# A change to a kernel

A Trainium2 kernel in raw Bass. Each change is traced through the code before it is run; then its result is given, and at the end why.

## The inputs

From the reference program:

~~~python
D_MODEL = 1024
BATCH = 1
SEQ = 512
DEPTH = 1
GRID_W = 64
CTX_LEN = 256
SSD_EXPAND = 2
D_INNER = SSD_EXPAND * D_MODEL
SSD_HEADDIM = 64
SSD_HEADS = D_INNER // SSD_HEADDIM
SSD_GROUPS = 4
SSD_STATE = 128
SSD_CONV = 5
SSD_CHUNK = 128
D_BC = SSD_GROUPS * SSD_STATE
D_XBC = D_INNER + 2 * D_BC
POOL_WINDOWS = (2, 4, 8, 16)
POOL_WIDTH = D_MODEL
POOL_GROUPS = len(POOL_WINDOWS)
POOL_GROUP_DIM = POOL_WIDTH // POOL_GROUPS
IN_SPLITS = (D_INNER, D_INNER + D_XBC, D_INNER + D_XBC + 2 * SSD_HEADS,
             D_INNER + D_XBC + 2 * SSD_HEADS + POOL_WIDTH)
IN_COLS = IN_SPLITS[-1] + 2 * D_MODEL
MOE_GROUPS = 4
MOE_EXPERTS_PER_GROUP = 8
MOE_EXPERTS = MOE_GROUPS * MOE_EXPERTS_PER_GROUP
MOE_TOP_K = 2
D_EXPERT = 512
MOE_BLOCK = 256
DEEPNORM_ALPHA = (2.0 * DEPTH) ** 0.25
DEEPNORM_BETA = (8.0 * DEPTH) ** -0.25
NORM_EPS = 1e-5
HEAD_DIM = 64
ATTN_HEADS = 8
ATTN_WIDTH = ATTN_HEADS * HEAD_DIM
ROPE_DIM = HEAD_DIM // 4
ROPE_THETA = 500000.0
HG_HEADS = 4
def setup_inputs(seed=0):
    out = dict(first_inputs(seed))
    for name, value in second_inputs(seed + 1).items():
        if name != "x":
            out[name + "_2"] = value
    return out
def setup_inputs(seed=0):
    import zlib
    import numpy as np
    out = dict(_drawn_inputs(seed))
    spreads = {}
    factors = {'ctx': 3.192,
     'conv_b': 4.468,
     'd_skip': 3.529,
     'b_router_group': 4.961,
     'b_router_expert': 6.749,
     'ffn1_norm_2': 5.463,
     'mix_norm_2': 3.493,
     'q_norm_2': 8.0,
     'k_norm_2': 8.0,
     'hg_out_norm_2': 7.486,
     'ffn2_norm_2': 7.761}
    for name, (base, spread) in spreads.items():
        noise = np.random.default_rng([zlib.crc32(name.encode()), seed]).standard_normal(out[name].shape)
        drawn = base * np.exp(spread * noise) if base else spread * noise
        out[name] = __import__('jax').numpy.asarray(drawn.astype(out[name].dtype))
    for name, factor in factors.items():
        out[name] = (out[name] * factor).astype(out[name].dtype)
    return out
~~~

## The kernel

This version passes the check below. Parts that the changes do not touch are left out, as marked.

~~~python
from contextlib import ExitStack
import numpy as np
import concourse.bass as bass
from concourse import mybir
F32 = mybir.dt.float32
FR = mybir.dt.float32r
I32 = mybir.dt.int32
U32 = mybir.dt.uint32
ALU = mybir.AluOpType
ACT = mybir.ActivationFunctionType
AX = mybir.AxisListType
ALPHA = 2.0 ** 0.25
CAP = 128
NOV = 7
OVB = 3
NBLK = 32 + NOV
NRAW = 4
# ... lines 18 to 54 left out
class Signal:
    def __init__(self, sem, counted, step=1):
        self.sem, self.counted, self.step = sem, counted, step
        self.n, self.at = 0, {}
    def next(self, key=None):
        self.n += self.step
        if key is not None:
            self.at[key] = self.n
        return self.sem, self.step
    def mark(self, key):
        self.at[key] = self.n
    def when(self, key):
        return self.sem, self.counted.get(key, 1)
    def now(self):
        return self.sem, self.n
# ... lines 70 to 72 left out
    def wait_ge(self, sem, value):
        if value > self.passed.get(sem.name, 0):
            self.e.wait_ge(sem, value)
            self.passed[sem.name] = value
# ... lines 77 to 81 left out
    def take(self, pe, key):
        i, signal, done = self.free.pop(0)
        if signal is not None:
            pe.wait_ge(*signal.when(done))
        self.of[key] = i
        return self.banks[i]
    def give(self, key, signal, done):
        self.free.append((self.of[key], signal, done))
# ... lines 90 to 114 left out
        self.slot, self.before, self.half, self.half_before = [], [], [], []
        self.taken, self.done, self.lends, self.backs = {}, {}, [], []
        self.index = {key: n for n, (key, _kind) in enumerate(self.keys)}
        self.raw_free, self.half_free = [(i, None) for i in range(NRAW)], [(i, None) for i in range(NHL)]
        self.split, self.at, self.limit = 0, 0, len(self.keys)
# ... lines 120 to 161 left out
        self.pe_out, self.dve_out, self.act_out = pe_out, dve_out, act_out
# ... lines 163 to 165 left out
        self.n, self.key, self.hi, self.lo = n, key, hi, lo
class Weights:
    def __init__(self, nc, I, source, slots, halves, events, loads, w_hi, w_lo, pe_out):
        self.nc, self.I, self.source, self.slots, self.halves = nc, I, source, slots, halves
        self.loads, self.w_hi, self.w_lo, self.pe_out = loads, w_hi, w_lo, pe_out
        self.events, self.plan = [], Plan(events)
        self.n = self.loaded = self.hi_made = self.lo_made = 0
    def raw(self, slot, shape):
        w = shape[1] * shape[2]
        return self.slots[slot][:, 0:w].rearrange("p (a b) -> p a b", a=shape[1])
    def take(self, pe, *key, kind="split"):
        n = self.n
        self.n += 1
        self.events.append(("take", key, kind))
        slot, half = (self.plan.slot[n], self.plan.half[n]) if self.plan.keys else (0, 0)
        shape = resolve(self.I, key).shape
        w = shape[1] * shape[2]
        if kind == "raw":
            pe.wait_ge(*self.loads[slot].when(n))
            return Tile(n, key, self.raw(slot, shape), None)
        pe.wait_ge(*self.w_lo.when(n))
        return Tile(n, key, *(self.halves[:, half, j, 0:w].rearrange("p (a b) -> p a b", a=shape[1]) for j in range(2)))
    def done(self, tile):
        self.events.append(("done", tile.key, None))
        self.pe_out.mark(("used", tile.n))
# ... lines 191 to 196 left out
        for n, (_key, kind) in enumerate(plan.keys):
# ... lines 198 to 228 left out
    def hi(self, act, *key, taken=False):
        while self.hi_made < self.end(key, taken):
            n = self.hi_made
            self.hi_made += 1
            if self.plan.keys[n][1] == "raw":
                continue
            hi, _lo, raw = self.views(n)
            act.wait_ge(*self.loads[self.plan.slot[n]].when(n))
            if self.plan.half_before[n] is not None:
                act.wait_ge(*self.pe_out.when(("used", self.plan.half_before[n])))
            self.nc.scalar.activation(hi, raw, ACT.Copy).then_inc(*self.w_hi.next(n))
    def lo(self, dve, *key, taken=False):
        while self.lo_made < self.end(key, taken):
# ... lines 242 to 245 left out
            hi, lo, raw = self.views(n)
            dve.wait_ge(*self.w_hi.when(n))
            self.nc.vector.tensor_tensor(lo, raw, hi.bitcast(F32), ALU.subtract).then_inc(*self.w_lo.next(n))
def build(nc, I, outT, counted):
    first = counted is None
# ... lines 251 to 253 left out
    with ctx:
# ... lines 255 to 259 left out
        psum = Banks([ctx.enter_context(nc.psum_tensor(f"bank{i}", [128, 512], F32)) for i in range(8)],
                     counted.get("banks", {}))
        pe, dve, act, pool, sp = (Engine(e) for e in (nc.tensor, nc.vector, nc.scalar, nc.gpsimd, nc.sync))
        pe_out, dve_out, act_out, pool_out = (signal(n) for n in ("pe_out", "dve_out", "act_out", "pool_out"))
# ... lines 264 to 272 left out
        h2_out, tables_in, scattered, result_out = (signal(n, 16) for n in ("h2_out", "tables_in", "scattered", "result_out"))
# ... lines 274 to 277 left out
        at = [0]
# ... lines 279 to 296 left out
        def phase(start):
            cur[0] = start
# ... lines 299 to 304 left out
        raw = place("raw", [128, NRAW, 1024])
# ... lines 306 to 309 left out
        HTh = place("HTh", [128, 8, 512], FR)
        HTl = place("HTl", [128, 8, 512], FR)
        mod = place("mod", [128, 48, 2])
        sm = place("sm", [128, 80])
# ... lines 314 to 316 left out
        eidi = place("eidi", [128, NOV + 1], I32)
        ix = place("ix", [128, 2, NBLK], U32)
        SQ = place("SQ", [128, 512])
        RA = place("RA", [128, 512])
        TMP = [place(f"tmp{i}", [128, 512]) for i in range(6)]
# ... lines 322 to 334 left out
        XT = place("XT", [128, 8, 512])
        W1 = at[0]
# ... lines 337 to 369 left out
        ZB = [SQ2, RA]
        phase(W1)
# ... lines 372 to 375 left out
        phase(W0)
        UU = [[here(f"U{i}{p}", [128, 4, 256], FR) for p in "hl"] for i in range(2)]
        phase(AT)
        YPh = here("YPh", [128, 8, 512], FR)
        YPl = here("YPl", [128, 8, 512], FR)
        DD = [[here(f"D{i}{p}", [128, 2, 512], FR) for p in "hl"] for i in range(2)]
        phase(AT)
# ... lines 383 to 389 stand in the diff
        assert cur[0] <= AT + 8192
        phase(W1)
        XG = [here(f"XG{i}", [128, 1024]) for i in range(2)]
# ... lines 393 to 399 left out
        phase(W1)
        YI = here("YI", [128, 4, 2, 1024])
        YL = here("YL", [128, 4, 1024])
        phase(W1)
        FAh = here("FAh", [128, 11, 512], FR)
        FAl = here("FAl", [128, 11, 512], FR)
        phase(W1)
# ... lines 407 to 444 left out
        lg, g8, gm, m32, lm, vm = rc(4, 36), rc(4, 8), rc(4, 8), rc(4, 32), rc(4, 32), rc(4, 8)
        OH, ohs, ga, ex, wt = rc(4, 2, 32), rc(4, 32), rc(4, 1), rc(4, 2), rc(4, 8)
        cnt, ove, send, sst, t32, eid, rk = rc(32), rc(32), rc(32), rc(32), rc(32), rc(NOV + 1), rc(4, 32)
        X, Y_, Q, R1, BL = rc(4, 2), rc(4, 2), rc(4, 2), rc(4, 2), rc(4, 2)
        PRD = rc(4, 2, 32)
        LE = rc(NOV, 32)
        SBA = rc(8, 128)
        SBB = rc(8, 2, NBLK)
        fl = rc(2, NBLK)
# ... lines 454 to 460 stand in the diff
        rtok = sm[:, 64:72]
        mm, transpose = nc.tensor.matmul, nc.tensor.transpose
# ... lines 463 to 465 left out
        def K(name, w=128, p=128):
            return km[0:p, KM[name]:KM[name] + w]
        def C(name, i, w=1):
            return pc[:, PC[name] + i:PC[name] + i + w]
# ... lines 470 to 475 left out
        def cols(i, n=1):
            return slice(i * 128, (i + n) * 128)
        ring = Weights(nc, I, lambda k: resolve(I, k),
                       [raw[:, i, :] for i in range(NRAW)] + [early[:, i, :] for i in range(NMORE)]
                       + [more[:, i, :] for i in range(NMORE)], HLB, counted.get("tiles", []),
                       w_load + w_early + w_more, w_hi, w_lo, pe_out)
        def prod(bank, parts, start=True, stop=True, ready=None):
            n = len(parts)
            for i, (ah, al, bh, bl) in enumerate(parts):
                if ready:
                    pe.wait_ge(*ready[i])
                mm(bank, ah, bh, start=(start and i == 0), stop=False)
                mm(bank, ah, bl, start=False, stop=False)
                ins = mm(bank, al, bh, start=False, stop=(stop and i == n - 1))
            return ins
        def feature(bank, w, xh, xl, k0=0, n=8, **kw):
# ... lines 492 to 544 left out
        def pe_fill():
            for name in ("wz", "wg"):
                for q in range(16):
                    w = ring.take(pe, name, q)
                    bank = psum.take(pe, (name, q))
                    for half in range(2):
                        ks = range(4 * half, 4 * half + 4)
# ... lines 552 to 570 left out
        def pe_turn(key, srcs, signal, ready=None):
            bank = psum.take(pe, key)
            if ready:
                pe.wait_ge(*ready)
            for j, src in enumerate(srcs):
                ins = transpose(bank[:, cols(j)], src, K("ident"))
            ins.then_inc(*pe_out.next(key))
            psum.give(key, signal, key)
# ... lines 579 to 600 left out
        def pe_scan(gap):
# ... lines 602 to 604 left out
            prod(bank[0:64, :], [(w.hi[:, k, :], w.lo[:, k, :], HTh[:, k, :], HTl[:, k, :]) for k in range(8)],
                 ready=[dve_out.when(("ht", k)) for k in range(8)]).then_inc(*pe_out.next("dt"))
            psum.give("dt", act_out, "dt")
            prod(bank2[0:64, 0:256], [(w.hi[:, k, :], w.lo[:, k, :], HCh[:, k, :], HCl[:, k, :]) for k in range(8)],
                 ready=[dve_out.when(("hc", k)) for k in range(8)]).then_inc(*pe_out.next("dtc"))
# ... lines 610 to 747 left out
        def pe_norm(i):
            bank = psum.take(pe, ("mean", i))
            pe.wait_ge(*dve_out.when(("mean", i)))
            mm(bank[:, :], K("o1024"), SQ[:, :], start=True, stop=True).then_inc(*pe_out.next(("mean", i)))
            squares = pe_statistics(i)
            for j, _s in enumerate(squares):
                if j == 2:
                    psum.give(("mean", i), dve_out, ("centred", i, 7))
            psum.give(("square", i), act_out, ("ln", i))
        def pe_branches(gating):
            pe_out.mark("scan")
            for n in range(2):
                for c in range(8):
                    w = ring.take(pe, "wa", c, 1024 * n)
                    bank = psum.take(pe, ("wa", n, c))
                    feature(bank[:, :], w, YH, YL_, ready=[dve_out.when(("yh", n, k)) for k in range(8)]).then_inc(
# ... lines 764 to 768 left out
                if n == 0:
# ... lines 770 to 772 left out
                    pe.wait_ge(*pool_out.when(("sq", 15)))
                    mm(bank[:, :], K("o2048"), SQ[:, :], start=True, stop=True).then_inc(*pe_out.next("yzsum"))
                    psum.give("yzsum", act_out, ("ln", "yz"))
            for s_ in range(5):
# ... lines 777 to 789 left out
                if s_:
# ... lines 791 to 794 left out
                    for m in range(2):
# ... lines 796 to 798 left out
                        prod(bank[:, :], [(pw.hi[:, kk + k, cols(m)], pw.lo[:, kk + k, cols(m)], D[0][:, k, :],
# ... lines 800 to 803 left out
            for c in range(8):
                w = ring.take(pe, "wb", c)
                bank = psum.take(pe, ("wb", c))
                feature(bank[:, :], w, YPh, YPl, ready=[dve_out.when(("yp", k)) for k in range(8)]).then_inc(
# ... lines 808 to 810 left out
            for c in range(8):
                w = ring.take(pe, "wo", c)
                bank = psum.take(pe, ("wo", c))
                feature(bank[:, :], w, MGh, MGl, ready=[dve_out.when(("mg", k)) for k in range(8)]).then_inc(
# ... lines 815 to 839 stand in the diff
                for j in range(i + 1):
                    mm(bank[:, i * 32:(i + 1) * 32], K("sU") if j == i else K("ones"), ohs[:, j, :],
                       start=(j == 0), stop=(j == i))
            for j in range(4):
# ... lines 844 to 849 stand in the diff
                ins = mm(bank[:, 0:2 * NBLK], SBA[:, n, :], SBB[:, n, :, :].rearrange("p a b -> p (a b)"),
                         start=(n == 0), stop=(n == 7))
            ins.then_inc(*pe_out.next("blocks"))
            psum.give("blocks", dve_out, "fl")
            pe_out.mark("routed")
        def pe_experts(ring, psum, S, blocks):
            def turn_in(j):
                b = blocks[j][0]
                i = j % 2
                for q in range(2):
                    bank = psum.take(pe, ("xg", j, q))
                    pe.wait_ge(*S.gathered[i].when(j))
                    for k in range(4):
                        ins = transpose(bank[:, cols(k)], XG[i][:, cols(4 * q + k)], K("ident"))
# ... lines 864 to 916 left out
        def pe_ffn(name, w1, w3, w2):
            for half in range(2):
# ... lines 919 to 929 left out
                for c in range(8):
# ... lines 931 to 936 left out
                    feature(bank[:, :], w, FAh, FAl, k0=8, n=3, start=False,
                            ready=[dve_out.when(("fa", name, half, f)) for f in range(8, 11)]).then_inc(
# ... lines 939 to 1266 left out
        def act_rsqrt(key, out, bank, eps):
            activation(out, bank, ACT.Ln, bias=K(eps, 1)).then_inc(*act_out.next(("ln", *key)))
            act.wait_ge(*act_out.now())
            activation(out, out, ACT.Exp, scale=-0.5).then_inc(*act_out.next(("rs", *key)))
        def act_squares(i, k, signal, done):
            if k % 2:
                return
            j = k // 2
            act.wait_ge(*signal.when(done))
            if j > 1:
                act.wait_ge(*pe_out.when(("square", i, j - 2)))
            activation(TMP[2 + j % 2][:, :], XT[:, k, :], ACT.Square).then_inc(*act_out.next(("square", i, j)))
        def act_branches(gating):
# ... lines 1280 to 1292 left out
            for n in range(2):
                if n:
                    act.wait_ge(*pe_out.when("yzsum"))
                for k in range(8):
# ... lines 1297 to 1300 left out
                    activation(YH[:, k, :], TMP[i][:, :], ACT.Copy).then_inc(*act_out.next(("yh", n, k)))
                for c in range(8):
                    ring.hi(act, "wa", c, 1024 * n)
                    if n == 0:
                        act.wait_ge(*pe_out.when(("wa", 0, c)))
                        activation(ACC[:, c, :], psum[("wa", 0, c)][:, :], ACT.Copy).then_inc(
# ... lines 1307 to 1317 left out
            for s_ in range(5):
                if s_ < 4:
                    g = s_
                    ring.hi(act, "pm", g, 1, taken=True)
                    for j in range(2):
# ... lines 1323 to 1325 left out
                        activation(DD[g % 2][0][:, j, :], psum[("pm", g, j)][:, :], ACT.Copy).then_inc(
# ... lines 1327 to 1330 left out
                if s_:
# ... lines 1332 to 1334 left out
                    for m in range(2):
# ... lines 1336 to 1339 left out
                        activation(TMP[4 + m][:, :], psum[("pw", g, m)][:, :], ACT.Copy,
                                   scale=C("pool_scale", k)).then_inc(*act_out.next(("pw", g, m)))
                        act.wait_ge(*act_out.now())
                        activation(YPh[:, k, :], TMP[4 + m][:, :], ACT.Copy).then_inc(*act_out.next(("yp", k)))
                    if g % 2:
                        ring.hi(act, "pw", 2 * g - 2)
            for c in range(8):
                for half, name in enumerate(("ga", "gp")):
                    i = FETCH[(name, c)]
                    act.wait_ge(*fetched[i].when((name, c)))
                    activation(TMP[i][:, :], TMP[i][:, :], ACT.Sigmoid, bias=C("b_gate", 8 * half + c)).then_inc(
# ... lines 1351 to 1353 left out
            act.wait_ge(*dve_out.when(("mgd", 7)))
            for k in range(8):
# ... lines 1356 to 1375 stand in the diff
                    activation(HR[:, i, cols(4 * q, 4)].rearrange("p (t n) -> p t n", t=4),
                               psum[("hr", i, q)][:, :].rearrange("p (t n) -> p t n", t=4), ACT.Copy).then_inc(
                        *act_out.next(("hr", i, q)))
                act.wait_ge(*act_out.now())
                nc.scalar.dma_start(H2[cols(i), :], HR[:, i, :]).then_inc(*h2_out.next(i))
            act.wait_ge(*dve_out.when("wt"))
            activation(wt[:, :, 0:5], wt[:, :, 0:5], ACT.Exp).then_inc(*act_out.next("w"))
            act_out.mark("routed")
            act.wait_ge(*dve_out.when("routed"))
            act.wait_ge(*pool_out.when("routed"))
        def act_experts(ring, psum, S, blocks):
            def turn_in(j):
                i = j % 2
                for q in range(2):
# ... lines 1390 to 1392 left out
                    activation(XGh[i][:, 4 * q:4 * q + 4, :],
                               psum[("xg", j, q)][:, :].rearrange("p (k n) -> p k n", k=4), ACT.Copy).then_inc(
                        *S.act_out.next(("xg", j, q)))
            def last(j):
# ... lines 1397 to 1402 left out
                for n in range(2):
                    activation(YO[i][:, cols(4 * n, 4)], psum[("yo", j, n)][:, :], ACT.Copy).then_inc(
                        *S.act_out.next(("yo", j, n)))
            turn_in(0)
            for j, (b, e) in enumerate(blocks):
# ... lines 1408 to 1422 left out
                activation(GTh[i][:, :, :], psum[("gt", j)][:, :].rearrange("p (k n) -> p k n", k=4),
                           ACT.Copy).then_inc(*S.act_out.next(("gt", j)))
            last(len(blocks) - 1)
        def act_combine():
# ... lines 1427 to 1429 left out
            act.wait_ge(*h2_out.when(3))
            for i in range(4):
                act.wait_ge(*y_in[i].when("y"))
                activation(YL[:, i, :], YI[:, i, 0, :], ACT.Copy, scale=wk[:, i, 0:1]).then_inc(
# ... lines 1434 to 1498 left out
        def act_vi():
            for nm, dst in (("w2v", VV), ("w2i", HV)):
                for c in range(2):
                    ring.hi(act, nm, c, 1, taken=True)
                    for i in range(4):
# ... lines 1504 to 1507 left out
                        activation(dst[:, i, c * 256:(c + 1) * 256], psum[(nm, c, i)][:, 0:256], ACT.Copy,
                                   scale=rtok[:, 2 * i:2 * i + 1]).then_inc(*act_out.next((nm, c, i)))
# ... lines 1510 to 1584 left out
        def rest(out, whole, hi, key):
            tensor_tensor(out, whole, hi.bitcast(F32), ALU.subtract).then_inc(*dve_out.next(key))
# ... lines 1587 to 1604 left out
            tensor_scalar(mod[:, 32:40, :], mod[:, 32:40, :], 1.0, None, ALU.add).then_inc(*dve_out.next("mod"))
# ... lines 1606 to 1856 left out
        def dve_mean(i, k):
            if k:
                dve.wait_ge(*dve_out.now())
                tensor_tensor(SQ[:, :], SQ[:, :] if k > 1 else XT[:, 0, :], XT[:, k, :], ALU.add).then_inc(
                    *dve_out.next(("mean", i)))
        def dve_centred(i):
            dve.wait_ge(*pe_out.when(("mean", i)))
            for k in range(8):
                tensor_tensor(XT[:, k, :], XT[:, k, :], psum[("mean", i)][:, :], ALU.subtract).then_inc(
                    *dve_out.next(("centred", i, k)))
                dve_squares(i, k)
            dve.wait_ge(*act_out.when(("rs", i)))
        def dve_branches(gating):
# ... lines 1870 to 1899 left out
            for s_ in range(5):
# ... lines 1901 to 1909 left out
                if s_:
# ... lines 1911 to 1913 left out
                    for m in range(2):
                        k = 2 * g + m
                        dve.wait_ge(*act_out.when(("yp", k)))
                        rest(YPl[:, k, :], TMP[4 + m][:, :], YPh[:, k, :], ("yp", k))
                    if g % 2:
                        ring.lo(dve, "pw", 2 * g - 2)
            for c in range(8):
# ... lines 1921 to 1926 left out
                dve.wait_ge(*dve_out.now())
                dve.wait_ge(*pool_out.when(("gam", c)))
                tensor_tensor(ACC[:, c, :], ACC[:, c, :], TMP[i][:, :], ALU.add).then_inc(*dve_out.next(("mgd", c)))
            dve.wait_ge(*pe_out.when(("wb", 7)))
            for k in range(8):
                dve.wait_ge(*act_out.when(("mg", k)))
                rest(MGl[:, k, :], ACC[:, k, :], MGh[:, k, :], ("mg", k))
# ... lines 1934 to 1961 stand in the diff
            def reduce(out, a):
# ... lines 1963 to 1969 stand in the diff
            own()
            dve.wait_ge(*pe_out.when("lgT"))
            tensor_tensor(lg, psum["lgT"][:, 0:144].rearrange("p (t n) -> p t n", t=4),
                          pr[:, PR_RB:PR_RB + 36].unsqueeze(1).to_broadcast([128, 4, 36]), ALU.add).then_inc(
                *dve_out.next("lg"))
            own()
            nc.vector.tensor_copy(g8[:, :, 0:4], lg[:, :, 0:4]).then_inc(*dve_out.next())
# ... lines 1977 to 1988 left out
            tensor_tensor(lm, lg[:, :, 4:36], m32, ALU.mult).then_inc(*dve_out.next())
# ... lines 1990 to 2007 left out
            tensor_tensor(wt[:, :, 0:4], lg[:, :, 0:4], gm[:, :, 0:1].to_broadcast([128, 4, 4]),
                          ALU.subtract).then_inc(*dve_out.next())
            tensor_tensor(wt[:, :, 4:5], vm[:, :, 1:2], vm[:, :, 0:1], ALU.subtract).then_inc(*dve_out.next("wt"))
# ... lines 2011 to 2023 left out
            tensor_tensor(sst, send, ove, ALU.subtract).then_inc(*dve_out.next())
# ... lines 2025 to 2045 left out
            tensor_tensor(Y_, Y_, ex, ALU.subtract).then_inc(*dve_out.next())
# ... lines 2047 to 2069 left out
            nc.vector.tensor_copy(ix[:, :, :], fl).then_inc(*dve_out.next("ix"))
            tensor_tensor(LE, send.unsqueeze(1).to_broadcast([128, NOV, 32]), bc(K("iota", NOV), 32),
                          ALU.is_le).then_inc(*dve_out.next())
            own()
            reduce(eid[:, 0:NOV], LE)
            own()
            tensor_scalar(eid[:, 0:NOV], eid[:, 0:NOV], 31.0, None, ALU.min).then_inc(*dve_out.next())
            nc.vector.tensor_copy(eid[:, NOV:NOV + 1], send[:, 31:32]).then_inc(*dve_out.next())
            own()
            nc.vector.tensor_copy(eidi[:, :], eid).then_inc(*dve_out.next("eid"))
# ... lines 2080 to 2085 left out
            nc.vector.reciprocal(wk[:, :, 0:1], wt[:, :, 6:7]).then_inc(*dve_out.next())
            own()
# ... lines 2088 to 2102 stand in the diff
                for q in range(2):
                    h, l = XGh[i][:, 4 * q:4 * q + 4, :], XGl[i][:, 4 * q:4 * q + 4, :]
                    dve.wait_ge(*S.act_out.when(("xg", j, q)))
                    tensor_tensor(l, psum[("xg", j, q)][:, :].rearrange("p (k n) -> p k n", k=4), h.bitcast(F32),
                                  ALU.subtract).then_inc(*S.dve_out.next(("xg", j, q)))
# ... lines 2108 to 2111 left out
            for j, (b, e) in enumerate(blocks):
# ... lines 2113 to 2125 left out
                tensor_tensor(GTl[i][:, :, :], psum[("gt", j)][:, :].rearrange("p (k n) -> p k n", k=4),
                              GTh[i][:, :, :].bitcast(F32), ALU.subtract).then_inc(*S.dve_out.next(("gt", j)))
            last(len(blocks) - 1)
        def dve_combine():
# ... lines 2130 to 2135 left out
            for k in range(8):
                dve.wait_ge(*pe_out.when(("yl", k)))
                scalar_tensor_tensor(out=XT[:, k, :], in0=psum[("yl", k)][:, :], scalar=mod[:, 40 + k, 0:1],
                                     in1=XT[:, k, :], op0=ALU.mult, op1=ALU.add).then_inc(*dve_out.next(("moe", k)))
                dve_mean(2, k)
            tensor_tensor(gn_, C("ln2_g", 0, 8), C("n1", 0, 8), ALU.mult).then_inc(*dve_out.next())
            tensor_tensor(bn_, C("ln2_b", 0, 8), C("n1", 0, 8), ALU.mult).then_inc(*dve_out.next())
            dve_centred(2)
            for k in range(9):
                if k < 8:
                    tensor_tensor(XT[:, k, :], XT[:, k, :], RA[:, :], ALU.mult).then_inc(*dve_out.next(("n2m", k)))
# ... lines 2147 to 2149 left out
        def dve_scaled(name, k):
            dve.wait_ge(*act_out.when((name, k)))
            scalar_tensor_tensor(out=HTl[:, k, :], in0=XT[:, k, :], scalar=C(name, k), in1=HTh[:, k, :].bitcast(F32),
                                 op0=ALU.mult, op1=ALU.subtract).then_inc(*dve_out.next((name, k)))
        def dve_ffn(name, w1, w3, w2, after):
            for half in range(2):
                for f in range(11):
# ... lines 2157 to 2159 left out
                    dve.wait_ge(*act_out.when(("rs", name)))
# ... lines 2161 to 2361 left out
                nc.gpsimd.tensor_tensor(SQ[:, :], SQ[:, :], SQ3[:, :], ALU.add).then_inc(*pool_out.next(("sq", q)))
        def pool_scan():
            pool.wait_ge(*dve_out.when("sq0"))
            gating = iter(())
            for g in range(4):
# ... lines 2367 to 2378 left out
                for step in range(4):
                    for d in range(2):
# ... lines 2381 to 2383 left out
                        pool.wait_ge(*pool_out.now())
# ... lines 2385 to 2392 left out
        def pool_branches(gating):
            def fetch(key, src):
                n = fetches.index(key)
                i = n % 4
                if n > 3:
# ... lines 2398 to 2402 left out
                    elif last[0] == "ga":
                        pool.wait_ge(*pool_out.when(("gam", last[1])))
# ... lines 2405 to 2417 left out
            for n in range(2):
# ... lines 2419 to 2422 left out
                for c in range(8):
# ... lines 2424 to 2427 left out
                    pool.wait_ge(*act_out.when(("rs", "yz")))
                    nc.gpsimd.tensor_tensor(ACC[:, c, :], ACC[:, c, :], RA[:, :], ALU.mult).then_inc(
                        *pool_out.next(("a", c)))
# ... lines 2431 to 2437 left out
            nc.gpsimd.dma_start(XT[:, :, :], I["xT"]).then_inc(*x_again.next("x"))
            for c in range(8):
                fetch(("ga", c), GD[c])
                fetch(("gp", c), GD[8 + c])
                pool.wait_ge(*act_out.when(("ga", c)))
# ... lines 2443 to 2448 stand in the diff
                i, b = j % 2, blocks[j][0]
                if j > 1:
                    pool.wait_ge(*S.pe_out.when(("xg", j - 2, 1)))
                nc.gpsimd.indirect_dma_start(
                    XG[i][:, :], None, H2, bass.IndirectOffsetOnAxis(ap=ix[:, 0, b:b + 1], axis=0),
                    bounds_check=511, oob_is_err=False).then_inc(*S.gathered[i].next(j))
            def scatter(j):
# ... lines 2456 to 2459 left out
                nc.gpsimd.indirect_dma_start(
                    YD, bass.IndirectOffsetOnAxis(ap=ix[:, 1, b:b + 1], axis=0), YO[i][:, :], None,
# ... lines 2462 to 2478 left out
        def pool_rms(name):
            for k in range(1, 8):
                pool.wait_ge(*act_out.when(("sq", name, k)))
                if k > 1:
                    pool.wait_ge(*pool_out.when(("sumsq", name, k - 1)))
                nc.gpsimd.tensor_tensor(SQ[:, :], TMP[2][:, :] if k == 1 else SQ[:, :], TMP[2 + k % 2][:, :],
                                        ALU.add).then_inc(*pool_out.next(("sumsq", name, k)))
        def pool_mix():
# ... lines 2487 to 2492 left out
            for m in range(8):
# ... lines 2494 to 2496 left out
                pool.wait_ge(*pool_out.now())
                nc.gpsimd.tensor_tensor(TMP[4][:, :], n, CS[:, 0, :], ALU.mult).then_inc(*pool_out.next(("rot", m)))
                pool.wait_ge(*pool_out.now())
# ... lines 2500 to 2529 left out
        pe_router()
        act_router()
# ... lines 2532 to 2547 stand in the diff
        ring.load(sp, ring.start_of("f11", 0))
        pe_experts(ring, psum, S, blocks)
        act_experts(ring, psum, S, blocks)
        dve_experts(ring, psum, S, blocks)
        pool_experts(S, blocks)
# ... lines 2553 to 2558 stand in the diff
            o_load = [signal(f"o_load{i}", 16) for i in range(NRAW)]
            S = Signals(o_pe, o_dve, o_act, [signal(f"o_gathered{i}", 16) for i in range(2)], signal("o_scattered", 16))
            for e in engines:
# ... lines 2562 to 2565 left out
            def theirs(key):
                j = key[1]
                if j not in found:
                    found[j] = nc.sync.value_load(eidi[0:1, j:j + 1], min_val=0, max_val=31)
# ... lines 2570 to 2573 left out
            ring2 = Weights(nc, I, theirs, [raw[:, i, :] for i in range(NRAW)], HLB, counted.get("o_tiles", []), o_load,
# ... lines 2575 to 2582 left out
            for e in engines:
                for s in (o_pe, o_dve, o_act, S.scattered):
                    e.wait_ge(*s.now())
# ... lines 2586 to 2607 left out
        for c in range(8):
            sp.wait_ge(*dve_out.when(("f22", 1, c)))
            nc.sync.dma_start(outT[:, c, :], XT[:, c, :]).then_inc(*result_out.next(c))
        sp.wait_ge(*result_out.now())
# ... lines 2612 to 2626 left out
def _rows(w):
    k, n = w.shape
    return np.ascontiguousarray(w.reshape(k // 128, 128, n).transpose(1, 0, 2))
# ... lines 2630 to 2634 left out
def _constants():
# ... lines 2636 to 2691 left out
    al = np.concatenate([al[:, i, 0:128 * (i + 1)] for i in range(4)], axis=1)
    return {"km": km, "cs": cs, "al": c(al), "rst": c(rst), "pm": c(pm)}
def _lay_out(x):
# ... lines 2695 to 2697 left out
    pc = [_cols(a["b_ada"][0]), _cols(a["b_gate"][0]),
          a["conv_w"][0].reshape(5, 24, 128).transpose(2, 1, 0).reshape(128, 120), _cols(a["conv_b"][0]),
          _cols(a["ssd_norm_g"][0]), _cols(a["pool_scale"][0]), _cols(a["ln1_g"][0]), _cols(a["ln1_b"][0]),
          _cols(a["ln2_g"][0]), _cols(a["ln2_b"][0]), _cols(a["ffn1_norm_2"][0]), _cols(a["mix_norm_2"][0]),
          _cols(a["ffn2_norm_2"][0]), np.tile(a["q_norm_2"][0], 2)[:, None], np.tile(a["k_norm_2"][0], 2)[:, None],
          _cols(a["hg_lb_logits_2"][0]), _cols(a["hg_lb_logits_2"][1]), a["hg_out_norm_2"][0][:, None],
          np.stack([_cols(a["c"][0]), _cols(a["c_ctx"])], axis=2).reshape(128, 16)]
# ... lines 2705 to 2710 stand in the diff
        "pr": np.ascontiguousarray(np.broadcast_to(pr[None], (128, NPR))),
        "xT": _rows(np.ascontiguousarray(a["x"][0].T)), "ctxT": _rows(np.ascontiguousarray(a["ctx"][0].T)),
        "wada": _rows(a["w_ada"][0]), "wdt": _rows(w_in[:, 5120:5184]),
        "wz": _chunks(w_in[:, 0:2048]), "wxbc": _chunks(w_in[:, 2048:5120]),
# ... lines 2715 to 2721 stand in the diff
        "f11": _chunks(a["ffn1_w1_2"][0]), "f13": _chunks(a["ffn1_w3_2"][0]), "f12": _chunks(a["ffn1_w2_2"][0]),
        "f21": _chunks(a["ffn2_w1_2"][0]), "f23": _chunks(a["ffn2_w3_2"][0]), "f22": _chunks(a["ffn2_w2_2"][0]),
# ... lines 2724 to 2736 left out
~~~

## The check

Each version is built for the chip and then run in the instruction-level simulator with its race detector on. The run must end, and the outputs must be finite and agree with the reference within bounds. A version can fail by a data race, a semaphore race, a deadlock, NaN or inf, wrong values, a read of memory that it has not written, or a refusal by the build. The simulator fills memory that was never written with NaN and refuses most reads of bytes that still belong to an earlier tile.

## Change 1, to the kernel above

~~~diff
--- before.py
+++ after.py
@@ -383,7 +383,7 @@
         MGh = here("MGh", [128, 8, 512], FR)
         MGl = here("MGl", [128, 8, 512], FR)
         HF = here("HF", [128, 8, 512])
-        phase(W1)
+        phase(W1 + 2048)
         HR = here("HR", [128, 4, 1024])
         rt = here("rt", [128, 4900])
         LGT = here("LGT", [36, 512])
@@ -454,7 +454,10 @@
         em = rc(2, NBLK)
         aa = TMP[5][:, 0:384].rearrange("p (t h) -> p t h", t=6)
         dtr, ab, e_, u_, l_ = (TMP[i][:, 0:384] for i in range(5))
-        hg_, hb_ = sm[:, 0:8], sm[:, 8:16]
+        hgb = sm[:, 0:16].rearrange("p (k j) -> p k j", j=2)
+        hg_, hb_ = hgb[:, :, 0], hgb[:, :, 1]
+        ag_, ab_ = sm[:, 16:24], sm[:, 24:32]
+        gw = sm[0:64, 72:74]
         lw = sm[:, 16:40]
         dc = sm[:, 40:48]
         gn_, bn_ = sm[:, 48:56], sm[:, 56:64]
@@ -815,25 +818,52 @@
                     *pe_out.next(("wo", c)))
                 ring.done(w)
                 psum.give(("wo", c), dve_out, ("wo", c))
-            pe_norm(1)
+                if c == 0:
+                    raw_wr = ring.take(pe, "wr", 1, kind="raw")
+                    bank = psum.take(pe, "gw")
+                    pe.wait_ge(*dve_out.when("hgb"))
+                    for k in range(8):
+                        ins = mm(bank[0:64, 0:2], raw_wr.hi[:, k, :], hgb[:, k, :], start=(k == 0), stop=(k == 7))
+                    ins.then_inc(*pe_out.next("gw"))
+                    ring.done(raw_wr)
+                    psum.give("gw", dve_out, "gw")
+                elif c == 1:
+                    bank = psum.take(pe, ("shift", 1))
+                    pe.wait_ge(*dve_out.when(("wo", 0)))
+                    mm(bank[:, :], K("o128"), XT[:, 0, :], start=True, stop=True).then_inc(*pe_out.next(("shift", 1)))
+                    psum.give(("shift", 1), dve_out, ("centred", 1, 7))
+                elif c == 6:
+                    wr = ring.take(pe, "wr", 0)
+                    lg_bank, mean, square = (psum.take(pe, k) for k in ("lg", ("mean", 1), ("square", 1)))
+                    pe_logits(lg_bank, wr, range(6))
+                    pe.wait_ge(*pool_out.when(("sum", 1, 6)))
+                    mm(mean[:, :], K("o1024"), SQ[:, :], start=True, stop=False)
+                    pe.wait_ge(*pool_out.when(("sumsq", 1, 6)))
+                    mm(square[:, :], K("o1024"), TMP[4][:, :], start=True, stop=False)
+            pe_logits(lg_bank, wr, (6,))
+            pe.wait_ge(*dve_out.when(("centred", 1, 7)))
+            mm(mean[:, :], K("o1024"), XT[:, 7, :], start=False, stop=True).then_inc(*pe_out.next(("mean", 1)))
+            pe.wait_ge(*act_out.when(("sq", 1, 7)))
+            mm(square[:, :], K("o1024"), TMP[3][:, :], start=False, stop=True).then_inc(*pe_out.next(("square", 1)))
+            pe_logits(lg_bank, wr, (7,)).then_inc(*pe_out.next("lg"))
+            ring.done(wr)
+            psum.give(("square", 1), dve_out, ("var", 1))
+            psum.give(("mean", 1), dve_out, ("moved", 1, 7))
+            psum.give("lg", dve_out, "lgm")
+        def pe_logits(bank, w, ks):
+            for k in ks:
+                pe.wait_ge(*dve_out.when(("h2", k)))
+                mm(bank[0:64, :], w.hi[:, k, :], HTh[:, k, :], start=(k == 0), stop=False)
+                mm(bank[0:64, :], w.hi[:, k, :], HTl[:, k, :], start=False, stop=False)
+                ins = mm(bank[0:64, :], w.lo[:, k, :], HTh[:, k, :], start=False, stop=(k == 7))
+            return ins
         def pe_router():
-            pe_out.mark("normed")
-            w = ring.take(pe, "wr", 0)
-            bank = psum.take(pe, "lg")
-            prod(bank[0:36, :], [(w.hi[:, k, :], w.lo[:, k, :], HTh[:, k, :], HTl[:, k, :]) for k in range(8)],
-                 ready=[dve_out.when(("h2", k)) for k in range(8)]).then_inc(*pe_out.next("lg"))
-            ring.done(w)
-            psum.give("lg", act_out, "lg")
             bank = psum.take(pe, "lgT")
             pe.wait_ge(*act_out.when("lg"))
             for i in range(4):
                 ins = transpose(bank[:, i * 36:(i + 1) * 36], LGT[:, cols(i)], K("ident", 36, 36))
             ins.then_inc(*pe_out.next("lgT"))
             psum.give("lgT", dve_out, "lg")
-            for i in range(4):
-                for q in range(2):
-                    pe_turn(("hr", i, q), [HF[:, 4 * q + k, cols(i)] for k in range(4)], act_out,
-                            dve_out.when(("h2", 7)))
             bank = psum.take(pe, "rank")
             pe.wait_ge(*dve_out.when("ohs"))
             for i in range(4):
@@ -844,6 +874,10 @@
                 ins = mm(bank[:, 128:160], K("ones"), ohs[:, j, :], start=(j == 0), stop=(j == 3))
             ins.then_inc(*pe_out.next("rank"))
             psum.give("rank", dve_out, "rk")
+            for i in range(4):
+                for q in range(2):
+                    pe_turn(("hr", i, q), [HF[:, 4 * q + k, cols(i)] for k in range(4)], act_out,
+                            act_out.when(("h2f", 7)))
             bank = psum.take(pe, "blocks")
             pe.wait_ge(*dve_out.when("sbb"))
             for n in range(8):
@@ -1356,20 +1390,27 @@
                 activation(MGh[:, k, :], ACC[:, k, :], ACT.Copy).then_inc(*act_out.next(("mg", k)))
             for c in range(8):
                 ring.hi(act, "wo", c)
+                for k in ((), (0, 1))[c] if c < 2 else (c,):
+                    act.wait_ge(*dve_out.when(("centred", 1, k)))
+                    activation(HTh[:, k, :], XT[:, k, :], ACT.Copy, scale=hg_[:, k:k + 1]).then_inc(
+                        *act_out.next(("h2", k)))
+                    if k > 1:
+                        act.wait_ge(*pool_out.when(("sumsq", 1, max(k - 2, 1))))
+                    activation(TMP[2 + k % 2][:, :], XT[:, k, :], ACT.Square).then_inc(*act_out.next(("sq", 1, k)))
+            act.wait_ge(*pe_out.when(("mean", 1)))
+            activation(TMP[0][:, :], psum[("mean", 1)][:, :], ACT.Square).then_inc(*act_out.next(("mm", 1)))
+            act.wait_ge(*dve_out.when(("var", 1)))
+            act_rsqrt((1,), RA[:, :], TMP[5][:, :], "eps5")
+        def act_router():
+            act.wait_ge(*dve_out.when("lgs"))
+            activation(LGT[:, :], LGT[:, :], ACT.Identity, bias=gw[0:36, 1:2]).then_inc(*act_out.next("lg"))
+            ring.hi(act, "wr", 0)
             for k in range(8):
-                act_squares(1, k, dve_out, ("centred", 1, k))
-            act.wait_ge(*pe_out.when(("square", 1, 3)))
-            act_rsqrt((1,), RA[:, :], psum[("square", 1)][:, :], "eps5")
-            for k in range(8):
-                act.wait_ge(*dve_out.when(("h2f", k)))
-                activation(HTh[:, k, :], HF[:, k, :], ACT.Copy).then_inc(*act_out.next(("h2", k)))
-            for k in range(8):
-                activation(XT[:, k, :], XT[:, k, :], ACT.Identity, scale=C("ln1_g", k), bias=C("ln1_b", k)).then_inc(
+                act.wait_ge(*pool_out.when(("xn", k)))
+                activation(HF[:, k, :], XT[:, k, :], ACT.Identity, scale=hg_[:, k:k + 1], bias=hb_[:, k:k + 1]).then_inc(
+                    *act_out.next(("h2f", k)))
+                activation(XT[:, k, :], XT[:, k, :], ACT.Identity, scale=ag_[:, k:k + 1], bias=ab_[:, k:k + 1]).then_inc(
                     *act_out.next(("ln1", k)))
-        def act_router():
-            ring.hi(act, "wr", 0)
-            act.wait_ge(*pe_out.when("lg"))
-            activation(LGT[:, :], psum["lg"][0:36, :], ACT.Copy).then_inc(*act_out.next("lg"))
             for i in range(4):
                 for q in range(2):
                     act.wait_ge(*pe_out.when(("hr", i, q)))
@@ -1934,28 +1975,57 @@
             dve.wait_ge(*x_again.when("x"))
             for c in range(8):
                 tensor_scalar(XT[:, c, :], XT[:, c, :], ALPHA, None, ALU.mult).then_inc(*dve_out.next())
+            dve.wait_ge(*dve_out.when("mod"))
+            tensor_tensor(hg_, C("ln1_g", 0, 8), mod[:, 32:40, 0], ALU.mult).then_inc(*dve_out.next())
+            tensor_tensor(hb_, C("ln1_b", 0, 8), mod[:, 32:40, 0], ALU.mult).then_inc(*dve_out.next())
+            dve.wait_ge(*dve_out.now())
+            tensor_tensor(hb_, hb_, mod[:, 24:32, 0], ALU.add).then_inc(*dve_out.next("hgb"))
+            tensor_scalar(ag_, C("ln1_g", 0, 8), ALPHA, None, ALU.mult).then_inc(*dve_out.next())
+            tensor_scalar(ab_, C("ln1_b", 0, 8), ALPHA, None, ALU.mult).then_inc(*dve_out.next())
             for c in range(8):
                 ring.lo(dve, "wo", c)
                 dve.wait_ge(*pe_out.when(("wo", c)))
-                dve.wait_ge(*dve_out.when("mod"))
                 dve.wait_ge(*dve_out.now())
                 scalar_tensor_tensor(out=XT[:, c, :], in0=psum[("wo", c)][:, :], scalar=mod[:, 16 + c, 0:1],
                                      in1=XT[:, c, :], op0=ALU.mult, op1=ALU.add).then_inc(*dve_out.next(("wo", c)))
-                dve_mean(1, c)
-            tensor_tensor(hg_, C("ln1_g", 0, 8), mod[:, 32:40, 0], ALU.mult).then_inc(*dve_out.next())
-            tensor_tensor(hb_, C("ln1_b", 0, 8), mod[:, 32:40, 0], ALU.mult).then_inc(*dve_out.next())
-            dve.wait_ge(*dve_out.now())
-            tensor_tensor(hb_, hb_, mod[:, 24:32, 0], ALU.add).then_inc(*dve_out.next())
-            dve_centred(1)
-            for k in range(9):
-                if k < 8:
-                    tensor_tensor(XT[:, k, :], XT[:, k, :], RA[:, :], ALU.mult).then_inc(*dve_out.next())
-                    dve.wait_ge(*dve_out.now())
-                    tensor_scalar(HF[:, k, :], XT[:, k, :], hg_[:, k:k + 1], hb_[:, k:k + 1], ALU.mult,
-                                  ALU.add).then_inc(*dve_out.next(("h2f", k)))
-                if k:
-                    dve.wait_ge(*act_out.when(("h2", k - 1)))
-                    rest(HTl[:, k - 1, :], HF[:, k - 1, :], HTh[:, k - 1, :], ("h2", k - 1))
+                if c == 0:
+                    dve.wait_ge(*pe_out.when("gw"))
+                    tensor_scalar(gw[:, 0:1], psum["gw"][0:64, 0:1], -1.0, None, ALU.mult).then_inc(*dve_out.next())
+                    nc.vector.tensor_copy(gw[:, 1:2], psum["gw"][0:64, 1:2]).then_inc(*dve_out.next("gw"))
+                    for x in XG:
+                        nc.vector.memset(x[:, :], 0.0).then_inc(*dve_out.next("xg0"))
+                    continue
+                dve.wait_ge(*pe_out.when(("shift", 1)))
+                dve.wait_ge(*dve_out.now())
+                for k in (0, 1) if c == 1 else (c,):
+                    tensor_tensor(XT[:, k, :], XT[:, k, :], psum[("shift", 1)][:, :], ALU.subtract).then_inc(
+                        *dve_out.next(("centred", 1, k)))
+                for k in (0, 1) if c == 1 else (c,):
+                    dve.wait_ge(*act_out.when(("h2", k)))
+                    dve.wait_ge(*dve_out.when(("centred", 1, k)))
+                    scalar_tensor_tensor(out=HTl[:, k, :], in0=XT[:, k, :], scalar=hg_[:, k:k + 1],
+                                         in1=HTh[:, k, :].bitcast(F32), op0=ALU.mult, op1=ALU.subtract).then_inc(
+                        *dve_out.next(("h2", k)))
+            def moved(k):
+                dve.wait_ge(*pe_out.when(("mean", 1)))
+                dve.wait_ge(*act_out.when(("sq", 1, k)))
+                dve.wait_ge(*dve_out.when(("h2", k)))
+                tensor_tensor(XT[:, k, :], XT[:, k, :], psum[("mean", 1)][:, :], ALU.subtract).then_inc(
+                    *dve_out.next(("moved", 1, k)))
+            moved(0)
+            dve.wait_ge(*pe_out.when(("square", 1)))
+            dve.wait_ge(*act_out.when(("mm", 1)))
+            tensor_tensor(TMP[5][:, :], psum[("square", 1)][:, :], TMP[0][:, :], ALU.subtract).then_inc(
+                *dve_out.next(("var", 1)))
+            dve.wait_ge(*pe_out.when("lg"))
+            scalar_tensor_tensor(out=LGT[:, :], in0=psum[("mean", 1)][0:36, :], scalar=gw[0:36, 0:1],
+                                 in1=psum["lg"][0:36, :], op0=ALU.mult, op1=ALU.add).then_inc(*dve_out.next("lgm"))
+            moved(1)
+            dve.wait_ge(*act_out.when(("rs", 1)))
+            dve.wait_ge(*dve_out.when("lgm"))
+            tensor_tensor(LGT[:, :], LGT[:, :], RA[0:36, :], ALU.mult).then_inc(*dve_out.next("lgs"))
+            for k in range(2, 8):
+                moved(k)
         def dve_router():
             def own():
                 dve.wait_ge(*dve_out.now())
@@ -1963,7 +2033,6 @@
                 nc.vector.tensor_reduce(out, a, AX.X, ALU.add).then_inc(*dve_out.next())
             def flat(a):
                 return a.rearrange("p a b -> p (a b)")
-            dve.wait_ge(*pe_out.when("normed"))
             nc.vector.memset(g8, -1e30).then_inc(*dve_out.next())
             nc.vector.memset(t32, 0.0).then_inc(*dve_out.next())
             ring.lo(dve, "wr", 0)
@@ -2088,15 +2157,6 @@
             tensor_tensor(wk[:, :, 1:2], wk[:, :, 0:1], wt[:, :, 4:5], ALU.mult).then_inc(*dve_out.next())
             dve_out.mark("routed")
             own()
-            dve.wait_ge(*pe_out.when("routed"))
-            dve.wait_ge(*act_out.when("routed"))
-            dve.wait_ge(*pool_out.when("routed"))
-            dve.wait_ge(*h2_out.when(3))
-            for x in XG:
-                nc.vector.memset(x[:, :], 0.0).then_inc(*dve_out.next("xg0"))
-            dve.wait_ge(*act_out.when(("ln1", 7)))
-            for k in range(8):
-                tensor_scalar(XT[:, k, :], XT[:, k, :], ALPHA, None, ALU.mult).then_inc(*dve_out.next("routed2"))
         def dve_experts(ring, psum, S, blocks):
             def turn_in(j):
                 i = j % 2
@@ -2443,6 +2503,22 @@
                 pool.wait_ge(*pool_out.when(("a", c)))
                 nc.gpsimd.tensor_tensor(ACC[:, c, :], ACC[:, c, :], TMP[FETCH[("ga", c)]][:, :], ALU.mult).then_inc(
                     *pool_out.next(("gam", c)))
+            for k in range(1, 7):
+                pool.wait_ge(*dve_out.when(("centred", 1, k)))
+                if k > 1:
+                    pool.wait_ge(*pool_out.when(("sum", 1, k - 1)))
+                nc.gpsimd.tensor_tensor(SQ[:, :], XT[:, 0, :] if k == 1 else SQ[:, :], XT[:, k, :], ALU.add).then_inc(
+                    *pool_out.next(("sum", 1, k)))
+                pool.wait_ge(*act_out.when(("sq", 1, k)))
+                if k > 1:
+                    pool.wait_ge(*pool_out.when(("sumsq", 1, k - 1)))
+                nc.gpsimd.tensor_tensor(TMP[4][:, :], TMP[2][:, :] if k == 1 else TMP[4][:, :], TMP[2 + k % 2][:, :],
+                                        ALU.add).then_inc(*pool_out.next(("sumsq", 1, k)))
+            pool.wait_ge(*act_out.when(("rs", 1)))
+            for k in range(8):
+                pool.wait_ge(*dve_out.when(("moved", 1, k)))
+                nc.gpsimd.tensor_tensor(XT[:, k, :], XT[:, k, :], RA[:, :], ALU.mult).then_inc(
+                    *pool_out.next(("xn", k)))
             pool_out.mark("routed")
         def pool_experts(S, blocks):
             def gather(j):
@@ -2532,16 +2608,11 @@
         dve_router()
         ring.lend()
         ring.load(sp, ring.loads_before(1))
-        for e in (pe, dve, act, pool, sp):
-            e.wait_ge(*dve_out.when("eid"))
-        nov = nc.values_load(eidi[0:1, NOV:NOV + 1], min_val=0, max_val=NOV)
         pool.wait_ge(*dve_out.when("xg0"))
+        pool.wait_ge(*dve_out.when("ix"))
         pool.wait_ge(*h2_out.when(3))
-        pool.wait_ge(*pe_out.when("routed"))
-        pool.wait_ge(*act_out.when("routed"))
         sp.wait_ge(*pe_out.when("routed"))
         sp.wait_ge(*act_out.when("routed"))
-        sp.wait_ge(*dve_out.when("routed2"))
         sp.wait_ge(*h2_out.when(3))
         S = Signals(pe_out, dve_out, act_out, gathered, scattered)
         blocks = [(e, e) for e in range(32)]
@@ -2553,6 +2624,9 @@
         for s in (pe_out, dve_out, act_out):
             s.mark("experts")
         engines = (pe, dve, act, pool, sp)
+        for e in engines:
+            e.wait_ge(*dve_out.when("eid"))
+        nov = nc.values_load(eidi[0:1, NOV:NOV + 1], min_val=0, max_val=NOV)
         passed = [dict(e.passed) for e in engines]
         with nc.If(nov > 0):
             o_pe, o_dve, o_act, o_hi, o_lo = (signal("o_" + n) for n in ("pe", "dve", "act", "hi", "lo"))
@@ -2705,6 +2779,7 @@
     pr = np.concatenate([a["dt_bias"].reshape(-1), a["a_log"].reshape(-1), a["d_skip"].reshape(-1),
                          a["b_router_group"].reshape(-1), a["b_router_expert"].reshape(-1)])
     wre = a["w_router_expert"][0].transpose(1, 0, 2).reshape(1024, 32)
+    wr = np.concatenate([a["w_router_group"][0], wre, np.zeros((1024, 28), np.float32)], axis=1)
     ab = w2
     r = {
         "pc": np.ascontiguousarray(np.concatenate(pc, axis=1)),
@@ -2715,7 +2790,7 @@
         "wu": _rows(w_in[:, 5184:6208]), "wg": _chunks(w_in[:, 6208:8256]),
         "pw": _rows(a["pool_w"][0].reshape(1024, 256)),
         "wa": _chunks(a["w_branch_a"][0]), "wb": _chunks(a["w_branch_b"][0]), "wo": _chunks(a["w_out"][0]),
-        "wr": _rows(np.concatenate([a["w_router_group"][0], wre], axis=1)),
+        "wr": _rows(wr),
         "eg": _parts(a["w_expert_gate"][0]), "eu": _parts(a["w_expert_up"][0]), "ed": _parts(a["w_expert_down"][0]),
         "w2in": _chunks(np.concatenate([ab[:, 0:1024], ab[:, 1536:2560], ab[:, 3072:3584]], axis=1)),
         "w2v": _rows(ab[:, 1024:1536]), "w2i": _rows(ab[:, 2560:3072]), "wo2": _chunks(a["w_out_2"][0]),
~~~

### Trace

1. The diff in order.
- `phase(W1 + 2048)` moves HR, rt and LGT up by 2048 words.
- The sm views change: `hgb` over 0:16, `ag_`/`ab_` over 16:32, `gw` at 72:74 on 64 partitions.
- `pe_branches` drops `pe_norm(1)`. It adds the raw tile wr 1 with bank "gw" (c=0), bank ("shift", 1) (c=1), tile wr 0 with banks "lg", ("mean", 1) and ("square", 1) (c=6), and a tail after the loop.
- `pe_router` loses the logits, and the hr transposes move after "rank".
- ACT makes HTh and the squares inside the wo loop, then does rsqrt, the LGT bias, HF and ln1.
- DVE computes hgb, centres by the shift, makes HTl, then moved, var, lgm and lgs. It clears XG early.
- The "normed" and "routed" waits leave DVE.
- Pool gains running sums in SQ and TMP[4], and the product by RA.
- The `nov` load moves after the experts, and the joins before them are fewer.
- The host array wr is padded from 36 to 64 columns.

2. Space. XG0 and XG1 take W1 to W1+2048. HR then takes 4096 words, rt 4904 and LGT 512, ending at W1+11560. The next line asserts `cur[0] <= AT + 8192`, so AT-W1 must be at least 3368. The lines defining AT are left out, so this cannot be formed. HF starts at AT+8192, so passing the assert keeps LGT off HF. What lived at W1 before the early XG memset is also left out (lines 372 to 375).

3. Algebra. Logits of the normed input are rs·(W·(hg·x) − mean·(W·hg)) + W·hb. `gw[:, 0:1]` holds −W·hg, lgm computes mean·gw0 + lg, lgs multiplies by RA, and ACT adds `gw[0:36, 1:2]`. The signs agree. Subtracting the shift from every chunk does not alter the normalised result. Variance is square − mean², and the mean covers SQ (chunks 0 to 6) plus XT 7. The squares are TMP[4] (0 to 6) plus TMP[3], which k=7 writes as `2 + 7 % 2`. These are complete.

4. Does the weight ring deliver wr 0? PE takes wo 0, wr 1, wo 1 to wo 6, wr 0, wo 7, so wr 0 has a lower number than wo 7. `hi` and `lo` run `while self.hi_made < self.end(key, taken)`, and the calls for wo 7 therefore pass wr 0. ACT reaches that call after sq 6, DVE after h2 6, and neither needs wr 0. This stands, subject to `end` in left-out lines. Whether `resolve` accepts ("wr", 1) also lies in left-out lines.

5. Operands. The gw matmul reads a raw float32 tile [128, 64] and `hgb[:, k, :]`, two adjacent float32 words, and writes bank[0:64, 0:2], inside one bank. The lgm instruction `in0=psum[("mean", 1)]`, `in1=psum["lg"]` gives VectorE two tensor inputs from PSUM. The Trainium skill's PSUM page says a VectorE instruction may take at most one, the second being read as zeros with no error. That is a real hardware concern; whether the build or simulator objects is not stated. The var instruction has one PSUM input and TMP[0], which is fine.

6. Correction to the weight of step 5: lgm comes late, after `pe_out` "lg". Whatever stops the run earlier matters first, and a build refusal of lgm would still precede any simulated stop. No printed line or skill statement gives such a refusal.

7. PSUM banks on PE. The pool has 8 banks. `take` does `self.free.pop(0)` and waits on the stored signal, while `give` appends to the tail at once. Suppose all 8 are listed at wo 0, order 0 to 7:
- wo 0 takes 0, list 1,2,3,4,5,6,7,0.
- gw takes 1, list 2,3,4,5,6,7,0,1.
- wo 1 takes 2, list 3,4,5,6,7,0,1,2.
- shift takes 3, given with `dve_out, ("centred", 1, 7)`, list 4,5,6,7,0,1,2,3.
- wo 2 takes 4, wo 3 takes 5, wo 4 takes 6, wo 5 takes 7, wo 6 takes 0. List 1,2,3,4,5,6,7,0.
- At c=6, after the give of wo 6: lg takes 1, mean takes 2, square takes 3.

8. Is the square's bank free by then? Bank 3 carries the wait for ("centred", 1, 7). DVE produces it only in its c=7 trip: `dve.wait_ge(*pe_out.when(("wo", c)))` with c=7, then the XT 7 update, then the subtraction. PE issues wo 7 in the next trip of its loop, after this `psum.take`. PE waits for DVE's centred 7, and DVE waits for PE's wo 7.

9. Could something loosen that? If a bank were still held at wo 0, the list would be shorter and shift's bank would come up even earlier, at mean or lg. If the start order differed, the rotation is the same: shift is given to the tail, and the eighth later take (wo 2 to 6, lg, mean, square) gets it. All takes in the wo loop are printed, and no give intervenes at the front. PE's `passed` cannot already hold the value, since no earlier PE wait names a later `dve_out` count. `when` reads the counted value from the previous build, which is centred 7's true number. The cycle is closed.

10. Do ACT or Pool break it? ACT's c=7 trip has a wait for centred 7. Pool finishes sumsq 6 and waits for rs 1. Neither increments `dve_out`, so nothing frees PE.

11. Remaining places. moved(k) waits for pe mean, act sq and its own h2, so the readers of XT are done. The Pool write of TMP[4] at k=1 follows centred 1, by which time DVE has finished the yp reads. The early XG memset no longer overlaps HR. `nov` is loaded after an "eid" wait on every engine. These show no earlier failure.

12. Weighing. The bank cycle of steps 7 to 9 holds on every schedule and comes before lgm executes. The two-PSUM-input instruction of step 5 ranks second, with a smaller chance of being a build refusal. The forecast is a deadlock at PE's take of ("square", 1) during c=6.

Verdict before the run: it deadlocks (chance of passing: 6 in 100).

### Result

The version was refused by the build.

~~~text
AssertionError: scalar_tensor_tensor: in0 and in1 cannot both be in PSUM; an instruction reads at most one non-scalar input from PSUM (copy one to SBUF first)
  line 2807, in kernel: counted = program(_bacc.Bacc("TRN2", target_bir_lowering=False, num_devices=1), arrays, None)
  line 2696, in program: return build(nc, aps, out, counted)
  line 2604, in build: dve_branches(gatings[2])
  line 2021, in dve_branches: scalar_tensor_tensor(out=LGT[:, :], in0=psum[("mean", 1)][0:36, :], scalar=gw[0:36, 0:1],
~~~

## Trying a fix

Step 5 found the refusal: the message's `in0` and `in1` are `psum[("mean", 1)]` and `psum["lg"]` in lgm, kernel line 2021. Splitting lgm through LGT leaves one PSUM input each. The bank cycle of steps 7 to 9 waits behind it, so shift's give moves too.

~~~diff
--- before.py
+++ after.py
@@ -832,8 +832,8 @@
                     pe.wait_ge(*dve_out.when(("wo", 0)))
                     mm(bank[:, :], K("o128"), XT[:, 0, :], start=True, stop=True).then_inc(*pe_out.next(("shift", 1)))
-                    psum.give(("shift", 1), dve_out, ("centred", 1, 7))
                 elif c == 6:
                     wr = ring.take(pe, "wr", 0)
                     lg_bank, mean, square = (psum.take(pe, k) for k in ("lg", ("mean", 1), ("square", 1)))
+                    psum.give(("shift", 1), dve_out, ("centred", 1, 7))
                     pe_logits(lg_bank, wr, range(6))
                     pe.wait_ge(*pool_out.when(("sum", 1, 6)))
@@ -2019,6 +2019,7 @@
                 *dve_out.next(("var", 1)))
             dve.wait_ge(*pe_out.when("lg"))
-            scalar_tensor_tensor(out=LGT[:, :], in0=psum[("mean", 1)][0:36, :], scalar=gw[0:36, 0:1],
-                                 in1=psum["lg"][0:36, :], op0=ALU.mult, op1=ALU.add).then_inc(*dve_out.next("lgm"))
+            tensor_scalar(LGT[:, :], psum[("mean", 1)][0:36, :], gw[0:36, 0:1], None, ALU.mult).then_inc(*dve_out.next())
+            dve.wait_ge(*dve_out.now())
+            tensor_tensor(LGT[:, :], LGT[:, :], psum["lg"][0:36, :], ALU.add).then_inc(*dve_out.next("lgm"))
             moved(1)
             dve.wait_ge(*act_out.when(("rs", 1)))
~~~

Each half of lgm reads one PSUM bank, with a wait between them. With shift's bank held until the three takes, square gets the bank of wo 2 and wo 7 that of wo 3, both freed by earlier DVE work. Space is unchanged. Risks remain in left-out lines: the old contents under the early XG memset, `lw` sharing columns with `ag_`, and the thinner joins before the experts. Chance of passing: 60 in 100.

The patched version failed with a data race.

~~~text
PsumBankConflict: PSUM bank conflict (core 0): Activation READ(bank5) and the earlier DVE READ(bank5) both use PSUM bank 5, partitions 0-31, and nothing orders them: the earlier instruction is DVE instruction #953 and engine Activation is only synchronized with DVE instructions through #951. Two engines may not access one 2048-byte PSUM bank within the same 32-partition quadrant at the same time, reads included and whether or not their bytes overlap (here partitions 0-127 on DVE and 0-127 on Activation): the bank is one single-ported RAM per partition and the hardware does not arbitrate. On trn2 the NEFF runs to completion and NRT reports TRAINIUM_NC_ERROR_TYPE_PSUM_COLLISION (NRT_EXEC_COMPLETED_WITH_ERR, code 1004), a colliding read can return corrupted data and a colliding Activation or DVE write is mostly dropped; measured for every pairing of a PE write, an Activation read or write and a DVE read or write in one block, clean across quadrants and across banks. Order the two with a semaphore wait, or put them on different banks. (neuron-cc's scheduler fences such pairs, in a pass c
~~~

### A second try, on top of the first

The build refusal is gone and the run passes PE's takes, so a fault that the refusal hid now shows. The message gives one bank, 5, read on partitions 0-127 by Activation and by DVE instruction #953, with Activation synchronized only through #951. DVE's order ends with centred 7, then h2 7, then `moved(0)`, which fits #951, #952 and #953. `moved(0)` subtracts `psum[("mean", 1)]`, while ACT squares the same bank for ("mm", 1); both wait only for PE's mean, which waited for centred 7. The change brought both lines. The message is cut after that. A repair can order `moved(0)` after ACT's read. DVE already waits for ("mm", 1) before var, so `moved(0)` belongs after var; every later DVE read of that bank then follows too.

~~~diff
--- before.py
+++ after.py
@@ -2013,9 +2013,9 @@
                 tensor_tensor(XT[:, k, :], XT[:, k, :], psum[("mean", 1)][:, :], ALU.subtract).then_inc(
                     *dve_out.next(("moved", 1, k)))
-            moved(0)
             dve.wait_ge(*pe_out.when(("square", 1)))
             dve.wait_ge(*act_out.when(("mm", 1)))
             tensor_tensor(TMP[5][:, :], psum[("square", 1)][:, :], TMP[0][:, :], ALU.subtract).then_inc(
                 *dve_out.next(("var", 1)))
+            moved(0)
             dve.wait_ge(*pe_out.when("lg"))
             tensor_scalar(LGT[:, :], psum[("mean", 1)][0:36, :], gw[0:36, 0:1], None, ALU.mult).then_inc(*dve_out.next())
~~~

After the wait for ("mm", 1), ACT no longer reads the mean bank, since its rsqrt reads TMP[5], so DVE's remaining reads have it alone. No cycle arises: ACT's square needs only PE's mean. Banks and space stay as they were. What remains is code not yet reached: the router's overlap of old regions and the thinner joins before the experts, partly in left-out lines. Chance of passing: 66 in 100.

The patched version passed the check.

The run confirms the whole patch, not run on a chip. The patch cures both faults for the check and keeps the change, giving up the overlap of `moved(0)` with ACT's square. Moving shift's give was never tested alone, and no run met the bank cycle.

"Both wait only for PE's mean" is false: `moved` also has `dve.wait_ge(*act_out.when(("sq", 1, k)))` and `dve.wait_ge(*dve_out.when(("h2", k)))`. For k=0 neither orders it with ACT's read of the mean bank: ACT squares chunk 0 before that read, and the second wait is on DVE's own work. The first try's "Step 5 found the refusal" is also too strong: step 5 found the operand pair and left the build's answer open.

## Why change 1 failed

The deciding rule is the Trainium skill's PSUM page: one PSUM tensor input per VectorE instruction; `gw[0:36, 0:1]` is a pointer scalar and does not count. The same page forbids VectorE and ScalarE to access one bank and quadrant together, reads included.

Before the change ACT alone read `psum["lg"]`, DVE alone read the mean bank, and `dve_centred` paired that bank with XT in SBUF.

On a chip. The build refuses this version, so no program exists and nothing reaches a chip.

The trace in hindsight. Step 12 is false where it ranks step 5's finding second and forecasts a deadlock; steps 5 and 6 had left the build's answer open. The cited page forbids the operand pair, the check lists a refusal by the build among its failures, and both `psum[...]` views stand in one printed call. Step 6 itself noted that a refusal precedes any simulated stop, so the pair had to be ranked ahead of the cycle.

The bank cycle of steps 7 to 9 recounts correctly under the start it supposes, and step 9's remark on rotation carries it to other orders of the eight banks. It is likely a real second fault, but no run met it, since the first try moved shift's give together with lgm.

Step 11 looked for an earlier failure and missed a collision that comes later than the bank cycle. It checked the readers of XT before `moved(k)`, but not who else reads the mean bank. ACT's `activation(TMP[0][:, :], psum[("mean", 1)][:, :], ACT.Square)` was unordered with `moved(0)`.

To carry over. When a change fuses two matmul results in one VectorE instruction, count its tensor inputs that lie in PSUM; a pointer scalar and the output do not count. With more than one, expect a build refusal like the one here, ranked ahead of any deadlock that only a run could meet. Then list the engines that access each bank in each 32-partition quadrant: two different engines on the same quadrant of a bank need an order even when neither writes.
